# A change to a kernel

A Trainium2 kernel in raw Bass. Each change is traced through the code before it is run; then its result is given, and at the end why.

## The inputs

From the reference program:

~~~python
D_MODEL = 1024
BATCH = 1
SEQ = 256
DEPTH = 2
GRID_W = 64
CTX_LEN = 256
CHUNK = 64
SHORT_CONV = 3
GLA_HEADS = 4
GLA_DK = 128
GLA_DV = 256
GLA_GATE_RANK = 16
GLA_GATE_TAU = 16.0
SSD_HEADS = 16
SSD_HEADDIM = 64
SSD_STATE = 128
SSD_GROUPS = 2
DT_MIN = 0.001
DT_MAX = 0.1
CONF_CH = D_MODEL
CONF_KERNEL = 31
GDN_HEADS = 8
GDN_DK = 128
GDN_DV = 128
N_EXPERTS = 16
EC_CAPACITY = 2
EXPERT_FF = D_MODEL
GLA_QK = GLA_HEADS * GLA_DK
GLA_V = GLA_HEADS * GLA_DV
SSD_INNER = SSD_HEADS * SSD_HEADDIM
SSD_BC = SSD_GROUPS * SSD_STATE
GDN_QK = GDN_HEADS * GDN_DK
GDN_V = GDN_HEADS * GDN_DV
AB_SPLITS = (GLA_QK, GLA_QK, GLA_V, GLA_V, 2 * GLA_GATE_RANK, SSD_INNER, SSD_INNER, SSD_BC, SSD_BC, 2 * SSD_HEADS)
IN_AB = 2 * GLA_QK + 2 * GLA_V + 2 * GLA_GATE_RANK + 2 * SSD_INNER + 2 * SSD_BC + 2 * SSD_HEADS
AB_MIX = GLA_V + SSD_INNER
CD_SPLITS = (CONF_CH, CONF_CH, GDN_QK, GDN_QK, GDN_V, GDN_V, 2 * GDN_HEADS, 2 * GDN_HEADS)
CD_MIX = CONF_CH + GDN_V
~~~

The reference program's inputs, by name, type and shape:

~~~text
x: float32 [1, 256, 1024]
c: float32 [1, 1024]
ctx: float32 [1, 256, 1024]
c_ctx: float32 [1024]
mod_w: float32 [2, 1024, 6144]
mod_b: float32 [2, 6144]
norm1_g: float32 [2, 1024]
norm2_g: float32 [2, 1024]
ab_w_in: float32 [1, 1024, 5696]
ab_b_in: float32 [1, 5696]
ab_w_out: float32 [1, 2048, 1024]
ab_b_out: float32 [1, 1024]
gla_w_gate2: float32 [1, 2, 16, 512]
gla_b_gate2: float32 [1, 2, 512]
gla_norm_g: float32 [1, 1024]
ssd_conv_w: float32 [1, 3, 1536]
ssd_conv_b: float32 [1, 1536]
ssd_dt_bias: float32 [1, 2, 16]
ssd_a_log: float32 [1, 2, 16]
ssd_d: float32 [1, 16]
ssd_norm_g: float32 [1, 1024]
cd_w_in: float32 [1, 1024, 6176]
cd_b_in: float32 [1, 6176]
cd_w_out: float32 [1, 2048, 1024]
cd_b_out: float32 [1, 1024]
conf_dw_w: float32 [1, 31, 1024]
conf_dw_b: float32 [1, 1024]
conf_ln_g: float32 [1, 1024]
conf_ln_b: float32 [1, 1024]
gdn_conv_w: float32 [1, 3, 3072]
gdn_a_log: float32 [1, 2, 8]
gdn_dt_bias: float32 [1, 2, 8]
gdn_norm_g: float32 [1, 1024]
moe_router: float32 [2, 1024, 16]
moe_w1: float32 [2, 16, 1024, 1024]
moe_w3: float32 [2, 16, 1024, 1024]
moe_w2: float32 [2, 16, 1024, 1024]
final_norm_g: float32 [1024]
~~~

## The kernel

This version passes the check below. Parts that the changes do not touch are left out, as marked.

~~~python
from contextlib import ExitStack
import concourse.bass as bass
from concourse import mybir
ALU = mybir.AluOpType
ACT = mybir.ActivationFunctionType
F32 = mybir.dt.float32
I32 = mybir.dt.int32
BF16 = mybir.dt.bfloat16
AX = mybir.AxisListType
P = 128
D = 1024
KD = D // P
SEQ = 256
T = 2 * SEQ
# ... lines 15 to 17 left out
GH, GDV = 4, 256
# ... lines 19 to 42 left out
RING = 3
# ... lines 44 to 68 left out
    def mod(layer, r):
        return [(f"mod{layer}{r}", i, 1) for i in range(2)]
# ... lines 71 to 90 left out
        self.first, self.at, self.landed, self.place = {}, {}, [], []
# ... lines 92 to 98 left out
def hybrid_backbone(nc, A, out):
    rg = Ring()
    assert tuple(rg.place[rg.first[f"moe{layer}"]] % RING for layer in range(2)) == MOE_SLOT
    with ExitStack() as ctx:
# ... lines 103 to 108 left out
        ps = [bank01[:, 0, :], bank01[:, 1, :], bank23[:, 0, :], bank23[:, 1, :]] \
# ... lines 110 to 112 left out
        hT = sb("hT", [P, KD, T])
# ... lines 114 to 117 left out
        ones = sb("ones", [P, P])
# ... lines 119 to 122 left out
        small = sb("small", [P, T])
        rstd = sb("rstd", [P, T])
# ... lines 125 to 127 left out
        mrow = sb("mrow", [P, 512])
        dsk = sb("dsk", [P, SH])
        table = sb("table", [P, 1])
        def col(name, i=0, n=1):
            return cols[:, COL_AT[name] + i:COL_AT[name] + i + n]
        def mod(layer, part, k, s):
            return modT[:, layer, 2 * part + k // 4, k % 4, s:s + 1]
        with ExitStack() as st:
            mixA = sb("mixA", [P, 8, T], F32, st)
# ... lines 137 to 158 left out
            with ExitStack() as s2:
                zmix = sb("zmix", [P, 8, T], F32, s2)
                xs_t = sb("xs_t", [P, 8, NT, P], F32, s2)
                bmc = sb("bmc", [P, 2, T], F32, s2)
                cmc = sb("cmc", [P, 2, T], F32, s2)
                bm_t = sb("bm_t", [P, 2, NT, P], F32, s2)
                cpad = x[:, 0:3, :].rearrange("p a b -> p (a b)")[:, 0:4 * (SEQ + 2)].rearrange("p (a b c) -> p a b c", a=2, b=2)
                cacc = x[:, 4:6, :]
                s_in = sb("s_in", [P, 3, T], F32, s2)
                row1 = sb("row1", [P, T], F32, s2)
                sqb = sb("sqb", [P, T], F32, s2)
                dtT, acT, dtw, cdec, eal, albuf, nacT = [sb(f"ssd_g{i}", [P, NT, 64], F32, s2) for i in range(7)]
# ... lines 171 to 178 left out
                squared = [sqb[:, :], hT[:, 4, :], hT[:, 5, :], mrow[:, :]]
# ... lines 180 to 248 left out
        landed = [sem(f"landed{i}") for i in range(RING)]
        w_used = sem("w_used")
# ... lines 251 to 255 left out
        S = {}
        def sg(name):
            if name not in S:
                S[name] = sem(name)
            return S[name]
# ... lines 261 to 264 left out
        def slot(n):
            return ring[:, rg.place[n] % RING, :, :]
        def ring_quarters(layer, gi, q, n=1):
            at = ring_place(layer, gi, q) % (4 * RING)
            return ring[:, :, :, :].rearrange("p a b n -> p (a b) n")[:, at:at + n, :].rearrange("p b n -> p (b n)")
        def load_experts(sp, first, layer):
# ... lines 271 to 290 left out
            else:
# ... lines 292 to 308 left out
                sp.dma_start(hT[:, :, SEQ:T], part(RING, 2048, 2048).rearrange("p (k t) -> p k t", t=SEQ)).then_inc(spare_in, 16)
# ... lines 310 to 354 left out
        PLAN = {"gla": plan("gla", AB_GLA, GLA_KINDS, "ab_b", 0), "ssd": plan("ssd", AB_SSD, SSD_KINDS, "ab_b", len(AB_GLA)),
                "cd": plan("cd", CD_ALL, CD_KINDS, "cd_b", 0)}
        PAIRS = [PLAN["gla"][j:j + 2] for j in range(1, 17, 2)] + [PLAN["ssd"][j:j + 2] for j in range(0, 20, 2)]
        GLA_PAIRS = 8
        t_gla = g_v[:, :, :, :].rearrange("p a t c -> p (a t c)")
        t_ssd = [s_in[:, i // 2, SEQ * (i % 2):SEQ * (i % 2) + SEQ] for i in range(6)] \
            + [v[:, SEQ * i:SEQ * i + SEQ] for v in (row1, sqb, x[:, 6, :], x[:, 7, :]) for i in range(2)] \
            + [v[:, :, :].rearrange("p t r -> p (t r)") for v in (eal, nacT)]
        def mixed_h(u, n, k):
            return t_gla[:, 1024 * n + SEQ * k:1024 * n + SEQ * k + SEQ] if u < GLA_PAIRS else t_ssd[4 * n + k]
        def part(u, n):
            if u < GLA_PAIRS:
                return (e1, e3)[n // 2][:, SEQ * (n % 2):SEQ * (n % 2) + SEQ]
            return (dtT, acT, dtw, cdec)[n][:, :, :].rearrange("p t r -> p (t r)")
        def pair_banks(u):
            return [ps[(u + 1 + n) % 4][:, 0:SEQ] for n in (0, 3, 1, 2)]
        def summed(n):
            return 4 + n
        def copied(u, n):
            return (1 if u < GLA_PAIRS else 9) + 4 * u + n
        def mixed(u, n):
# ... lines 376 to 381 stand in the diff
            return (cacc2 if p["group"] >= rg.first["cd"] else cacc)[:, p["conv"] % 2, :]
        def turn_source(p):
            if p["kind"] == "bm":
                return bmc[:, p["i"], :]
            if p["how"] == "conv":
# ... lines 387 to 391 left out
        SSD_KV = {z: v for v, z in enumerate([-4, -2, 0, 2, 4, 6, 13, 15, 17, 19, 21, 23])}
        SSD_ACC = {z: v for v, z in enumerate([-2, 0, 2, 4, 6, 8, 16, 17, 19, 21, 23, 25])}
# ... lines 394 to 419 left out
        def _(sp):
            sp.dma_start(cols[:, :], A["cols"]).then_inc(consts_in, 16)
            sp.dma_start(x[:, :, :], A["xT"].rearrange("(k p) t -> p k t", p=P)).then_inc(consts_in, 16)
            for n, (stage, i, dmas) in enumerate(rg.groups):
# ... lines 424 to 427 left out
                if n >= RING:
                    sp.wait_ge(w_used, n - RING + 1)
                load_group(sp, n, stage, i)
            for half in range(2):
                sp.wait_ge(sg("out_ready"), half + 1)
                sp.dma_start(out.rearrange("(k p) t -> p k t", p=P)[:, 4 * half:4 * half + 4, :],
                             hT[:, 4 * half:4 * half + 4, SEQ:T]).then_inc(sg("out_written"), 16)
            sp.wait_ge(sg("out_written"), 32)
        @block.tensor
        def _(pe):
            mm = nc.tensor.matmul
            def group_in(n):
                pe.wait_ge(landed[n % RING], rg.landed[n])
# ... lines 441 to 501 left out
            def norm_sum(i, k, cw):
                pe.wait_ge(sg("norm_squared"), KD // 2 + 8 * (i - 1) + k + 1)
                for g in range(4):
                    last = mm(norm_bank(i)[32 * g:32 * g + 32, 0:cw // 4], ones[:, 0:32], hT[:, k, norm_tokens(cw, g)],
                              start=(k == 0), stop=(k == KD - 1), tile_position=(0, 32 * g))
                if k == KD - 1:
                    last.then_inc(sg("norm_sums"), 1)
# ... lines 509 to 516 left out
            def pair(u, hook):
                a, b = PAIRS[u]
                wa, wb = weights(a), weights(b)
                pa, pb, pc, pd = pair_banks(u)
                def product(to, w, k0, right, start):
                    for k in range(4):
                        last = mm(to, w[:, k0 + k, :], right(k), start=(start and k == 0), stop=(k == 3), skip_group_check=True)
                    last.then_inc(sg("prod_done"), 1)
# ... lines 525 to 696 left out
            def ssd():
# ... lines 698 to 735 left out
                def outputs(k, q):
# ... lines 737 to 742 left out
                    for n in range(3 * q, 3 * q + 3):
# ... lines 744 to 746 left out
                        for hp in range(2):
                            half = slice(64 * hp, 64 * hp + 64)
                            right = mats[(4 * k + 2 * hp + kind - 1) % 8][:, tiles[t]] if kind else dskI[:, 2 * k + hp, :]
                            last = mm(ps[k % 4][half, tiles[t]], xs_t[:, k, t, half], right, start=False, stop=True,
                                      skip_group_check=True, tile_position=(0, 64 * hp))
# ... lines 752 to 778 left out
            def gdn():
                tiles = [slice(t * P, (t + 1) * P) for t in range(NT)]
                half = [slice(0, 64), slice(64, 128)]
# ... lines 782 to 784 left out
                def level_r(p, l):
# ... lines 786 to 789 left out
                    for d in range(2):
                        for t in range(NT):
                            if l < 6:
                                for hf in ((0, 1), (1, 0))[d]:
                                    r = half[hf]
                                    last = mm(U4[r, d ^ hf, t, :], S[r, d, t, r], H[r, d ^ hf, t, :], start=True, stop=True,
                                              skip_group_check=True, tile_position=(64 * hf, 64 * hf))
                            else:
                                to, of = half[d], half[1 - d]
                                last = mm(U4[to, d, t, :], S[of, d, t, to], H[of, 1, t, :], start=True, stop=True,
                                          skip_group_check=True, tile_position=(64 - 64 * d, 64 * d))
                    last.then_inc(sg("gdn_R"), 1)
                def level_p(p, l):
# ... lines 803 to 810 left out
                    for d in range(2):
                        for t in range(NT):
                            if l < 6:
                                for hf in ((0, 1), (1, 0))[d]:
                                    r, v = half[hf], d ^ hf
                                    last = mm(P4[r, v, t, :], H[r, v, t, :], Rs[r, v, t, :], start=True, stop=True,
                                              skip_group_check=True, tile_position=(64 * hf, 64 * hf))
                            else:
                                r = half[d]
                                last = mm(P4[r, d, t, :], H[r, 0, t, :], Rs[r, d, t, :], start=True, stop=True,
                                          skip_group_check=True, tile_position=(64 * d, 64 * d))
# ... lines 822 to 990 left out
                    conformer_squares(it)
            def out_projection_cd():
                first = rg.first["cdout"]
                def chunk(c, k0):
                    if c % 4 == 0 and k0 == 0:
# ... lines 996 to 1002 stand in the diff
                        last = mm(ps[c % 4][:, SEQ:T], w[:, k, :], conf[:, k, :] if k < 8 else og[:, k - 8, :], start=(k == 0), stop=(k == 15))
                    if k0 == 8:
                        last.then_inc(sg("out_done"), 1)
                        if c % 4 == 3:
                            pe.drain().then_inc(w_used, 1)
                pe.wait_ge(sg("gdn_Y6"), KD)
                for c in range(3):
                    chunk(c, 0)
                for g in range(4):
                    pe.wait_ge(sg("head_normed"), GH + g + 1)
# ... lines 1013 to 1015 left out
                chunk(3, 0)
                pe.wait_ge(sg("head_mixed"), GH + 3)
                for c in range(4):
                    chunk(c, 8)
                for c in range(4, 8):
                    chunk(c, 0)
                    if c == 7:
                        for k in range(7):
                            norm_sum(3, k, SEQ)
# ... lines 1025 to 1061 stand in the diff
                    for half in range(2):
                        m = 2 * i + half + 8 * layer
                        if i >= 1:
                            pe.wait_ge(sg("htok_copied"), m - 1)
                        for k in range(4):
                            last = nc.tensor.transpose(ps[1 + half][:, k * P:(k + 1) * P],
                                                       hT[:, 4 * half + k, t * P:(t + 1) * P], ident[:, :])
# ... lines 1069 to 1074 left out
                for k in range(KD):
                    h_wait(pe, 2 * layer + 1, k)
                    for t in tiles:
                        last = mm(ps[0][32 * t:32 * t + 32, 0:P], router[:, k, :], hT[:, k, t * P:t * P + P],
# ... lines 1079 to 1098 left out
            def experts(layer, streams):
                first = rg.first[f"moe{layer}"]
                def gather(q, b):
                    if q >= Q or b >= 2 * len(streams):
                        return
                    half, s = b // len(streams), streams[b % len(streams)]
# ... lines 1105 to 1133 left out
                def product(q, gi, kh, lhs, banks):
                    g = 12 * q + gi
                    n = first + g
                    if g == 12 * (Q - 1):
                        pe.wait_ge(early_in, 32 * layer + 16)
                    if g == RING:
                        pe.wait_ge(spare_in, 192 if layer else 16)
                    for k in range(4):
                        if g == 12 * Q - 1 and k == 2:
                            pe.wait_ge(early_in, 32 * layer + 32)
                        if expert_loads(layer, g) and k == expert_loads(layer, g)[0][0]:
                            if g < RING:
                                pe.wait_ge(landed[n % RING], rg.landed[n])
                            else:
                                pe.wait_ge(stream[g % 4], stream_landed(layer, g))
                        for s in streams:
                            for j in range(4):
                                last = mm(ps[banks + s][32 * j:32 * j + 32, :], lhs[s][:, 4 * kh + k, 32 * j:32 * j + 32],
                                          piece(g, k, j), start=(kh == 0 and k == 0), stop=(kh == 1 and k == 3),
                                          tile_position=(0, 32 * j))
                        if k < 3:
                            last.then_inc(sg("quarter_used"), 1)
                    last.then_inc(w_used, 1)
# ... lines 1157 to 1178 left out
                def turn_gates(u):
                    if u >= 2 * len(streams):
                        return
                    s, half = streams[u // 2], u % 2
# ... lines 1183 to 1276 left out
        def _(act):
# ... lines 1278 to 1286 left out
            def norm(i, layer, which, cw):
# ... lines 1288 to 1300 left out
                for k in range(NORM_ACT if i else KD):
                    act.wait_ge(sg("norm_scaled"), 8 * i + k + 1)
                    for s in range(2):
                        if s == 0 and cw < T:
                            continue
                        cc = slice(s * SEQ, (s + 1) * SEQ)
# ... lines 1307 to 1329 left out
            def kq_squares(p):
                act.wait_ge(sg("turn_copied"), p["turn"] + 1)
                first, v = (0, k_t) if p["kind"] == "k" else (4, q_t)
# ... lines 1333 to 1335 left out
            def finish_conv(p, dest, conv_bias):
                c = p["conv"]
                act.wait_ge(sg("conv_done"), c + 1)
                to = conv_sum(p)[:, p["c0"]:T] if dest(p) is None else dest(p)
# ... lines 1340 to 1342 left out
            def copy_part(u, n):
                order, bank = ((1, 0), (3, 3), (4, 1), (5, 0))[n]
# ... lines 1345 to 1388 left out
            def project(made, dest, conv_bias=None, between=None):
                waiting = None
                for j, p in enumerate(made):
                    bank, c0 = ps[p["no"] % 4], p["c0"]
# ... lines 1393 to 1450 left out
            def gdn():
# ... lines 1452 to 1482 left out
                def keys(n, d):
# ... lines 1484 to 1486 left out
                    A_(kcs[n % 3][:, T * d:T * d + T], ps[4 + d], ACT.Copy).then_inc(sg("gdn_kc"), 1)
                def queries(n):
# ... lines 1489 to 1494 left out
                    A_(qc, ps[4][:, 0:SEQ], ACT.Copy).then_inc(sg("gdn_kc"), 1)
# ... lines 1496 to 1513 left out
                for it in range(-1, KD + 1):
# ... lines 1515 to 1542 left out
                        A_(rkq[:, 6:8, :], rkq[:, 6:8, :], ACT.Sqrt).then_inc(sg("root_out"), 1)
                    if it == KD - 1:
                        act.wait_ge(sg("root_in"), 6)
                        A_(rstd[:, 0:SEQ], rstd[:, 0:SEQ], ACT.Sqrt).then_inc(sg("root_out"), 1)
                for k in range(KD):
                    act.wait_ge(sg("conf_scaled"), k + 1)
# ... lines 1549 to 1564 stand in the diff
                    t = (NT - n) + m // 2
                    act.wait_ge(sg("htok_turned"), 8 * layer + m + 1)
                    A_(htok[:, t, 512 * (m % 2):512 * (m % 2) + 512], ps[1 + m % 2][:, :], ACT.Copy).then_inc(sg("htok_copied"), 1)
                    if m == 1:
                        act.wait_ge(sg("logits_shifted"), layer + 1)
                        A_(aff[:, NT - n:NT, :], aff[:, NT - n:NT, :], ACT.Exp).then_inc(sg("aff_exp"), 1)
            def experts(layer, streams):
                def gather(q, b):
                    if q >= Q or b >= 2 * len(streams):
                        return
                    half, s = b // len(streams), streams[b % len(streams)]
                    act.wait_ge(sg("gathered"), gathered(layer, streams, q, b) + 1)
                    A_(xg[q % 2][s][:, 4 * half:4 * half + 4, :], ps[(4, 7)[b % 2]].rearrange("p (k c) -> p k c", k=4),
                       ACT.Copy).then_inc(sg("moe_xg"), 1)
                def gate(q, hf):
                    n = 2 * (Q * layer + q) + hf
                    act.wait_ge(w_used, used(layer, q, 4 * hf + 1))
# ... lines 1582 to 1591 left out
                def result(q, hd):
                    act.wait_ge(w_used, used(layer, q, 10 + hd))
# ... lines 1594 to 1611 left out
                cc = slice(0 if 0 in streams else SEQ, T)
                A_(table[:, :], ones[:, 0:1], ACT.Sqrt)
                for dt in range(KD):
                    act.wait_ge(sg("moe_added"), 8 * (Q * layer + Q - 1) + dt + 1)
                    A_(hT[:, dt, cc], x[:, dt, cc], ACT.Square).then_inc(sg("norm_squared"), 1)
# ... lines 1617 to 1624 left out
            def ssd_gates():
# ... lines 1626 to 1629 left out
                A_(dtw[:, :, :], dtw[:, :, :], ACT.Exp).then_inc(sg("gate_exps"), 1)
                modulation(0, 2)
            def ssd():
# ... lines 1633 to 1643 left out
                def square(c):
                    act.wait_ge(sg("ssd_gated"), c + 1)
                    if c >= 4:
                        act.wait_ge(sg("ssd_sums"), c - 3)
                    A_(squared[c % 4], zmix[:, c, :], ACT.Square).then_inc(sg("ssd_squares"), 1)
                def root(g):
                    act.wait_ge(sg("root_in"), g + 2)
                    A_(rstd[:, :], rstd[:, :], ACT.Sqrt).then_inc(sg("root_out"), 1)
# ... lines 1652 to 1657 left out
            def gla():
                def save(h):
                    act.wait_ge(sg("gla_o"), 2 * h + 2)
                    A_(g_q[:, h, :], ps[6][:, :], ACT.Copy)
                    A_(g_k[:, h, :], ps[7][:, :], ACT.Copy).then_inc(sg("gla_saved"), 1)
# ... lines 1663 to 1668 left out
                def turned(n):
# ... lines 1670 to 1673 left out
                    A_(kdt, src, ACT.Copy).then_inc(sg("gla_kdt"), 1)
# ... lines 1675 to 1690 left out
            def dest(p):
# ... lines 1692 to 1695 left out
                if p["how"] == "conv" and (p["kind"] == "xs" or p["group"] >= rg.first["cd"]):
                    return None
                return {"q": g_q, "k": g_k, "r": mixA, "z": zmix, "bm": bmc, "cm": cmc}[p["kind"]][:, p["i"], :]
            def ssd_conv_bias(p):
                return col("ssd_cb", {"xs": 0, "bm": 8, "cm": 10}[p["kind"]] + p["i"])
# ... lines 1701 to 1709 left out
            modulation(0, 1)
            act.dma_start(router[:, :, :], A["router"][0]).then_inc(sg("router_in"), 16)
            act.wait_ge(sg("conv_pads"), 1)
            project_ssd(dest, ssd_conv_bias)
            ssd_gates()
# ... lines 1715 to 1721 stand in the diff
            experts(0, (0, 1))
            norm(2, 1, 0, T)
            act.wait_ge(sg("cd_consts"), 1)
            project(PLAN["cd"], dest, lambda p: 0.0, between=gate_softplus)
            act.wait_ge(sg("glu_done"), KD)
# ... lines 1727 to 1729 left out
            out_projection(1, (1,))
# ... lines 1731 to 1735 left out
        def _(dve):
# ... lines 1737 to 1748 left out
            def squares(cw):
                for k in range(KD // 2, KD):
                    xk = x[:, k, T - cw:T]
                    V.tensor_tensor(hT[:, k, T - cw:T], xk, xk, ALU.mult).then_inc(sg("norm_squares2"), 1)
            def inverse_root(i, cw):
                n = cw // 4
                dve.wait_ge(sg("norm_sums"), i + 1)
                V.tensor_scalar(rstd[:, 0:n], norm_bank(i)[:, 0:n], 1.0 / D, 1e-6, ALU.mult, ALU.add).then_inc(sg("norm_ms"), 1)
                dve.wait_ge(sg("norm_root"), i + 1)
                V.reciprocal(rstd[:, 0:n], rstd[:, 0:n]).then_inc(sg("norm_inverse"), 1)
                dve.wait_ge(sg("norm_spread"), i + 1)
            def norm(i, cw):
# ... lines 1761 to 1764 left out
                for k in range(KD):
                    V.tensor_tensor(hT[:, k, c0:T], x[:, k, c0:T], norm_bank(i)[:, 0:cw], ALU.mult).then_inc(sg("norm_scaled"), 1)
# ... lines 1767 to 1771 left out
                for k in range(NORM_ACT, KD):
                    for s in range(c0 // SEQ, 2):
                        cc = slice(s * SEQ, (s + 1) * SEQ)
# ... lines 1775 to 1778 left out
            def gla_gap(n):
# ... lines 1780 to 1784 left out
                V.tensor_tensor(K1[d].rearrange("p (c j) -> p c j", j=CH), g3[:, :, edge:edge + 1].broadcast_to([P, NC, CH]),
                                g3, ALU.subtract).then_inc(sg("gla_gap"), 1)
# ... lines 1787 to 1812 left out
            def mix_h():
                c, l, lo, hi = slice(0, SEQ), slice(SEQ, T), slice(0, 4), slice(4, 8)
                t1, t2, t4, t3 = [t_gla[:, 1024 * n:1024 * n + 1024].rearrange("p (k t) -> p k t", t=SEQ) for n in range(4)]
                dve.wait_ge(sg("h_ready"), KD)
                for to, a, b in ((t1, hT[:, lo, l], hT[:, lo, c]), (t2, hT[:, hi, l], t1), (t4, hT[:, hi, c], t2), (t3, hT[:, hi, l], hT[:, lo, l])):
                    V.tensor_tensor(to, a, b, ALU.subtract).then_inc(sg("pair_out"), 1)
                    dve.drain()
            def pair_sum(u, n, dest):
                a, b = PAIRS[u]
                p, s, bank, order, c = ((a, 0, 2, 2, 0), (a, 1, 1, 6, 3), (b, 1, 0, 7, 2), (b, 0, 0, 7, 1))[n]
# ... lines 1823 to 1825 left out
                to = conv_pad(p)[:, s, 1:SEQ + 1] if p["how"] == "conv" else dest(p)[:, SEQ * s:SEQ * s + SEQ]
# ... lines 1827 to 1862 left out
            def convolve(p, taps):
# ... lines 1864 to 1869 left out
                to = conv_sum(p)[:, p["c0"]:T].rearrange("p (s t) -> p s t", t=SEQ)
# ... lines 1871 to 1970 left out
            def gdn():
                tiles = [slice(t * P, (t + 1) * P) for t in range(NT)]
                half = [slice(0, 64), slice(64, 128)]
# ... lines 1974 to 2053 left out
                def conformer_center(it, ks):
                    if it == KD - 1:
                        for k in ks:
                            V.tensor_tensor(conf[:, k, :], conf[:, k, :], rstd[:, 0:SEQ], ALU.subtract).then_inc(sg("conf_centered"), 1)
                def conformer_spread(it):
                    if it == KD - 1:
                        dve.wait_ge(sg("conf_sums"), 2)
                        V.tensor_scalar(rstd[:, 0:SEQ], ps[5][:, 0:SEQ], 1.0 / D, 1e-5, ALU.mult, ALU.add).then_inc(sg("root_in"), 1)
# ... lines 2062 to 2066 left out
                def conformer_scale(it, ks):
                    if it == KD:
                        for k in ks:
                            V.tensor_tensor(conf[:, k, :], conf[:, k, :], rstd[:, 0:SEQ], ALU.mult).then_inc(sg("conf_scaled"), 1)
# ... lines 2071 to 2116 left out
                for g in range(4):
                    dve.wait_ge(sg("head_turned"), GH + g + 1)
                    for e in range(2):
                        h = 2 * g + e
                        V.scalar_tensor_tensor(og[:, h, :], ps[4 + g][:, 256 * e:256 * e + 256], col("gdn_g", h), og[:, h, :], ALU.mult, ALU.mult)
                dve.drain().then_inc(sg("head_mixed"), 1)
            def final():
                inverse_root(4, SEQ)
                for k in range(KD):
# ... lines 2126 to 2140 stand in the diff
                    V.tensor_tensor(hT[:, c, cc], x[:, c, cc], x[:, c, cc], ALU.mult).then_inc(sg("norm_squared"), 1)
                dve.drain().then_inc(sg("x_ready"), 1)
            def route(layer, streams):
                n = 2 * len(streams)
                tl = slice(NT - n, NT)
                def over_experts(v):
# ... lines 2147 to 2155 left out
                V.tensor_tensor(aff[:, tl, :], lg, over_experts(rowst[:, 0, tl]), ALU.subtract).then_inc(sg("logits_shifted"), 1)
# ... lines 2157 to 2198 left out
                for i, s in enumerate(streams):
                    for half in range(2):
                        dve.wait_ge(sg("gates_turned"), 4 * layer + 2 * i + half + 1)
                        V.tensor_copy(gateT[:, s, 2 * half:2 * half + 2, :], ps[5 + half][:, :].rearrange("p (q t) -> p q t", q=2)).then_inc(sg("gates_copied"), 1)
                dve.drain().then_inc(sg("routed"), 1)
            def experts(layer, streams):
                def hidden(q, hf):
                    dve.wait_ge(w_used, used(layer, q, 4 * hf + 3))
# ... lines 2207 to 2210 left out
                def add(q, steps):
                    if q < 0:
                        return
                    for dt in steps:
                        dve.wait_ge(sg("moe_sum"), 8 * (Q * layer + q) + dt + 1)
                        for s in streams:
                            cc = slice(s * SEQ, (s + 1) * SEQ)
# ... lines 2218 to 2259 left out
            def ssd_sums():
# ... lines 2261 to 2313 left out
                    V.tensor_tensor(zmix[:, c, :], zmix[:, c, :], ps[c % 4], ALU.mult).then_inc(sg("ssd_gated"), 1)
# ... lines 2315 to 2338 left out
            def gla():
# ... lines 2340 to 2362 left out
                dve.wait_ge(sg("head_squares"), GH)
# ... lines 2364 to 2372 left out
                for h in range(GH):
                    dve.wait_ge(sg("head_turned"), h + 1)
                    for e in range(2):
                        c = 2 * h + e
                        last = V.scalar_tensor_tensor(mixA[:, c, :], ps[2 * (h % 2) + e][:, :], col("gla_g", c), mixA[:, c, :], ALU.mult, ALU.mult)
                    last.then_inc(sg("head_mixed"), 1)
            def dest(p):
                if p["group"] >= rg.first["cd"]:
                    return {"v": v_t, "q": q_t, "k": k_t}[p["kind"]][:, p["i"], :, :]
                return {"xs": xs_t, "bm": bm_t}[p["kind"]][:, p["i"], :, :]
            def cd_taps(p):
                return [col("gdn_cw", 24 * w + 8 * "qkv".index(p["kind"]) + p["i"]) for w in range(3)]
            def ssd_taps(p):
                return [col("ssd_cw", 12 * w + {"xs": 0, "bm": 8, "cm": 10}[p["kind"]] + p["i"]) for w in range(3)]
# ... lines 2387 to 2389 left out
            project_gla()
            gla()
            modulation(0, 1)
            V.memset(cpad[:, :, :, 0:1], 0.0)
            V.memset(cpad[:, :, :, SEQ + 1:SEQ + 2], 0.0)
            dve.drain().then_inc(sg("conv_pads"), 1)
# ... lines 2396 to 2402 stand in the diff
            norm(2, T)
            dve.wait_ge(sg("cd_consts"), 1)
            project(PLAN["cd"], dest, cd_taps, between=gate_softplus)
            dve.drain()
            gdn()
            out_projection(1, (1,), "cd_bout")
# ... lines 2409 to 2413 left out
        def _(pool):
# ... lines 2415 to 2417 left out
            G.memset(ones[:, :], 1.0)
# ... lines 2419 to 2441 left out
            def mix_weights(u):
                wa, wb = [weights(p) for p in PAIRS[u]]
                a11, a12, a21, a22 = wa[:, 0:4, :], wa[:, 4:8, :], wb[:, 0:4, :], wb[:, 4:8, :]
                pool.wait_ge(sg("prod_done"), 7 * u + 1)
                G.tensor_tensor(a11, a11, a21, ALU.subtract).then_inc(sg("weights_mixed"), 1)
                pool.drain()
                G.tensor_tensor(a21, a21, a22, ALU.add).then_inc(sg("weights_mixed"), 1)
                pool.wait_ge(sg("prod_done"), 7 * u + 3)
                pool.drain()
                G.tensor_tensor(a22, a22, a11, ALU.subtract).then_inc(sg("weights_mixed"), 1)
                pool.drain()
                G.tensor_tensor(a12, a12, a22, ALU.subtract).then_inc(sg("weights_mixed"), 1)
            def mix_h():
                c, l = slice(0, SEQ), slice(SEQ, T)
                t1, t2, t4, t3 = [t_ssd[4 * n:4 * n + 4] for n in range(4)]
                pool.wait_ge(sg("gla_o"), 2 * GH)
                for to, a, b in ((t1, [hT[:, k, l] for k in range(4)], [hT[:, k, c] for k in range(4)]),
                                 (t2, [hT[:, 4 + k, l] for k in range(4)], t1), (t4, [hT[:, 4 + k, c] for k in range(4)], t2),
                                 (t3, [hT[:, 4 + k, l] for k in range(4)], [hT[:, k, l] for k in range(4)])):
# ... lines 2461 to 2466 stand in the diff
                    if p["how"] == "token":
                        pool.wait_ge(sg("proj_evacuated"), p["no"] + 1)
                        e = slice(4 * (p["i"] // NT), 4 * (p["i"] // NT) + 4)
                        v = g_v[:, e, p["i"] % NT, :]
                        G.tensor_tensor(v, v, vbias[:, e, :], ALU.add).then_inc(sg("weights_mixed"), 1)
            def ssd():
# ... lines 2473 to 2478 left out
                for v, (g, d, i) in enumerate(SSD_ITEMS):
# ... lines 2480 to 2484 left out
                    if v >= 2:
                        pool.wait_ge(sg("kv"), 2 * GH + v - 1)
# ... lines 2487 to 2489 left out
            def gdn_masks():
# ... lines 2491 to 2504 left out
                for l in range(6):
# ... lines 2506 to 2517 left out
                    to = pmask[:, max(l - 1, 0), :]
# ... lines 2519 to 2534 left out
            def gdn():
                pool.wait_ge(sg("x_ready"), 2)
# ... lines 2537 to 2542 left out
                pool.wait_ge(w_used, rg.at["cd", 48] + 1)
# ... lines 2544 to 2553 left out
                def values(p, d):
# ... lines 2555 to 2558 left out
                    to = v1t[p % 2].rearrange("p (t c) -> p t c", c=P) if d else v_t[:, p, :, :]
# ... lines 2560 to 2597 left out
                    near_blocks(p)
                    decayed_queries(n)
            for u in range(GLA_PAIRS):
                mix_weights(u)
            gla_values()
            mix_h()
# ... lines 2604 to 2609 stand in the diff
    def put(name, vec, at=0):
        v = np.asarray(vec).reshape(-1, P).T
        got[:, COL_AT[name] + at:COL_AT[name] + at + v.shape[1]] = v
    def tiles(vec, order, place):
        for j, (kind, i) in enumerate(order):
            if kind != "small":
# ... lines 2616 to 2671 left out
    for gi, (name, half, kh) in enumerate(MOE_ORDER):
# ... lines 2673 to 2710 left out
~~~

## The check

Each version is built for the chip and then run in the instruction-level simulator with its race detector on. The run must end, and the outputs must be finite and agree with the reference within bounds. A version can fail by a data race, a semaphore race, a deadlock, NaN or inf, wrong values, a read of memory that it has not written, or a refusal by the build. The simulator fills memory that was never written with NaN and refuses most reads of bytes that still belong to an earlier tile. The race detector takes semaphore waits and drains, with what follows from them, as order. Queue order serves between TensorE's matmuls and transposes, except in the row-tile case below; on another engine it does not order a compute instruction's write after an earlier compute instruction's read, whatever the distance. It also counts as data races, when nothing orders them, two engines on one PSUM bank and 32-partition quadrant, reads included; two matmuls from different row tiles of one tiling mode into one bank and quadrant; and two Pool instructions in which different Q7 cores both read or both write the same 16 partitions, the cores being counted from each operand's start partition. A wait on an engine's compute instruction covers its earlier compute instructions. Most reads of SBUF or PSUM bytes last written under another tensor's name are refused, padding included.

## Change 1, to the kernel above

~~~diff
--- before.py
+++ after.py
@@ -376,6 +376,33 @@
             return (0 if u < GLA_PAIRS else 12) + 4 * u + n
         def weights(p):
             return slot(p["group"]).rearrange("p a (b k c) -> p (a b) k c", b=2, k=KD)[:, p["place"]]
+        OUT_ORDER = [(v, n) for v in range(2) for n in (1, 5)] + [(v, n) for v in range(2) for n in (2, 6, 4, 3, 7)] \
+            + [(v, n) for v in (2, 3) for n in (1, 5, 2, 6, 4, 3, 7)]
+        def out_product(v, n):
+            return 7 * len(PAIRS) + OUT_ORDER.index((v, n)) + 1
+        def out_summed(v, n):
+            return summed(4 * len(PAIRS)) + 3 + 4 * v + n
+        def out_banks(v):
+            return [ps[b][:, 0:SEQ] for b in (2 * (v % 2), 2 * (v % 2) + 1, 5, 6)]
+        def out_part(v, n):
+            if n in (1, 5):
+                return (small if n == 1 else sqb)[:, SEQ * (v % 2):SEQ * (v % 2) + SEQ]
+            return nacT[:, :, :].rearrange("p t r -> p (t r)") if n == 4 else mrow[:, 0:SEQ]
+        COPIES = [(0, 1), (0, 5), (1, 1), (1, 5)] + [(v, n) for v in range(2) for n in (6, 4)] \
+            + [(v, n) for v in (2, 3) for n in (1, 5, 6, 4)]
+        OUT_MIX = [(0, 1), (1, 1), (0, 0), (0, 2), (1, 2), (0, 4), (0, 3), (1, 4), (1, 3), (2, 1), (2, 2), (2, 4), (2, 3),
+                   (3, 1), (3, 2), (3, 4), (3, 3)]
+        def out_mixed(v, n):
+            return mixed(len(PAIRS), 0) + OUT_MIX.index((v, n)) + 1
+        mixed_out = {1: [bmc[:, i, SEQ * j:SEQ * j + SEQ] for i in range(2) for j in range(2)]
+                     + [cmc[:, i, SEQ * j:SEQ * j + SEQ] for i in range(2) for j in range(2)],
+                     2: [bm_t[:, i, :, :].rearrange("p t c -> p (t c)")[:, SEQ * j:SEQ * j + SEQ] for i in range(2) for j in range(2)]
+                     + [v[:, SEQ * j:SEQ * j + SEQ] for v in (s_in[:, 2, :], row1[:, :]) for j in range(2)],
+                     4: [rstd[:, SEQ * j:SEQ * j + SEQ] for j in range(2)]
+                     + [v[:, :, :].rearrange("p t r -> p (t r)") for v in (dtT, acT, dtw, cdec, eal, albuf)],
+                     3: [mixA[:, k, SEQ:T] for k in range(8)]}
+        def out_weights(c):
+            return slot(rg.first["about"] + c // 4)[:, c % 4, :].rearrange("p (k c) -> p k c", k=16)
         def conv_pad(p):
             return (cpad2 if p["group"] >= rg.first["cd"] else cpad)[:, p["conv"] % 2]
         def conv_sum(p):
@@ -996,7 +1023,7 @@
                         group_in(first + c // 4)
                     w = slot(first + c // 4)[:, c % 4, :].rearrange("p (k c) -> p k c", k=16)
                     if k0 == 0 and c >= 4:
-                        pe.wait_ge(sg("out_scaled"), 8 + c - 3)
+                        pe.wait_ge(sg("out_copied"), len(COPIES) + c - 3)
                     for k in range(k0, k0 + 8):
                         if c == 0 and k < 8:
                             pe.wait_ge(sg("conf_done"), k + 1)
@@ -1025,37 +1052,59 @@
                     chunk(c, 8)
                 norm_sum(3, 7, SEQ)
             def out_projection_ab():
-                first = rg.first["about"]
-                def chunk(c, k0):
-                    if c % 4 == 0 and k0 == 0:
-                        group_in(first + c // 4)
-                    w = slot(first + c // 4)[:, c % 4, :].rearrange("p (k c) -> p k c", k=16)
-                    if k0 == 0:
-                        pe.wait_ge(sg("ssd_gated"), min(8, c + 5))
-                        if c >= 4:
-                            pe.wait_ge(sg("out_scaled"), c - 3)
-                    for k in range(k0, k0 + 8):
-                        if c == 0 and k in (8, 12):
-                            pe.wait_ge(sg("head_mixed"), GH + k // 4 - 1)
-                        last = mm(ps[c % 4], w[:, k, :], (mixA if k < 8 else zmix)[:, k % 8, :], start=(k == 0), stop=(k == 15))
-                    if k0 == 8:
-                        last.then_inc(sg("out_done"), 1)
-                        if c % 4 == 3:
-                            pe.drain().then_inc(w_used, 1)
-                chunk(0, 0)
-                pe.wait_ge(sg("ssd_squares"), 8)
-                mm(ps[4], ones[:, :], squared[3], start=False, stop=True).then_inc(sg("ssd_sums"), 1)
-                for c in range(1, 4):
-                    chunk(c, 0)
-                for c in range(4):
-                    chunk(c, 8)
-                for c in range(4, 8):
-                    chunk(c, 0)
-                    if c == 7:
-                        for k in range(7):
+                def product(v, n):
+                    bank, half, k0, right, start = {1: (0, 0, 0, [mixA[:, k, 0:SEQ] for k in range(8)], True),
+                                                    5: (1, 1, 0, mixed_out[1], True),
+                                                    2: (2, 0, 8, [zmix[:, k, 0:SEQ] for k in range(8)], True),
+                                                    6: (0, 0, 0, mixed_out[2], False),
+                                                    4: (3, 1, 8, mixed_out[4], True),
+                                                    3: (1, 0, 8, [zmix[:, k, SEQ:T] for k in range(8)], False),
+                                                    7: (0, 1, 8, mixed_out[3], False)}[n]
+                    if n == 1:
+                        group_in(rg.first["about"] + v // 2)
+                        if v < 2:
+                            pe.wait_ge(sg("ssd_gated"), 5 + 2 * v)
+                        else:
+                            pe.wait_ge(sg("pair_out"), out_summed(v - 2, 4))
+                    if n == 5:
+                        if v < 2:
+                            pe.wait_ge(sg("ssd_gated"), 6 + 2 * v)
+                        pe.wait_ge(sg("weights_mixed"), out_mixed(0, 0) if v < 2 else out_mixed(v, 1))
+                    if n == 2 and v:
+                        pe.wait_ge(sg("pair_out"), out_summed(v - 1, 1))
+                    if n == 6:
+                        pe.wait_ge(sg("out_copied"), COPIES.index((v, 1)) + 1)
+                        pe.wait_ge(sg("weights_mixed"), out_mixed(v, 2))
+                        pe.wait_ge(sg("pair_out"), out_summed(0, 0) - 2)
+                    if n == 4:
+                        if v:
+                            pe.wait_ge(sg("out_copied"), COPIES.index((v - 1, 4)) + 1)
+                        pe.wait_ge(sg("pair_out"), out_summed(0, 0) - 1)
+                    if n == 3:
+                        pe.wait_ge(sg("out_copied"), COPIES.index((v, 5)) + 1)
+                        pe.wait_ge(sg("weights_mixed"), out_mixed(v, 4))
+                    if n == 7:
+                        pe.wait_ge(sg("out_copied"), COPIES.index((v, 6)) + 1)
+                        pe.wait_ge(sg("weights_mixed"), out_mixed(v, 3))
+                        pe.wait_ge(sg("pair_out"), out_summed(0, 0))
+                    w = out_weights(2 * v + half)
+                    for k in range(8):
+                        if v == 0 and n == 2 and k in (0, 4):
+                            pe.wait_ge(sg("head_mixed"), GH + 1 + k // 4)
+                        last = mm(out_banks(v)[bank], w[:, k0 + k, :], right[k], start=(start and k == 0), stop=(k == 7), skip_group_check=True)
+                    last.then_inc(sg("prod_done"), 1)
+                for v, n in OUT_ORDER:
+                    product(v, n)
+                    if (v, n) == (0, 1):
+                        pe.wait_ge(sg("ssd_squares"), 8)
+                        mm(ps[4], ones[:, :], squared[3], start=False, stop=True).then_inc(sg("ssd_sums"), 1)
+                    if n == 7 and v % 2:
+                        pe.drain().then_inc(w_used, 1)
+                    if (v, n) == (3, 4):
+                        for k in range(6):
                             norm_sum(1, k, T)
-                    chunk(c, 8)
-                norm_sum(1, 7, T)
+                for k in (6, 7):
+                    norm_sum(1, k, T)
             def route(layer, streams):
                 tiles = [t for t in range(NT) if t // 2 in streams]
                 def turn_tokens(i, t):
@@ -1549,16 +1598,22 @@
                     A_(conf[:, k, :], conf[:, k, :], ACT.Silu, bias=col("conf_bb", k), scale=col("conf_g", k)).then_inc(sg("conf_done"), 1)
                 act.wait_ge(sg("root_in"), 7)
                 A_(onr[:, :, :], onr[:, :, :], ACT.Sqrt).then_inc(sg("root_out"), 1)
+            def out_projection_ab():
+                for v, n in COPIES:
+                    act.wait_ge(sg("prod_done"), out_product(v, n))
+                    if v >= 2 or v and n not in (1, 5):
+                        act.wait_ge(sg("pair_out"), out_summed(v - (2 if n in (1, 5) else 1), 4))
+                    A_(out_part(v, n), out_banks(v)[{1: 0, 5: 1, 6: 0, 4: 3}[n]], ACT.Copy).then_inc(sg("out_copied"), 1)
             def out_projection(layer, streams):
-                act.wait_ge(sg("out_bias"), layer + 1)
+                act.wait_ge(sg("out_bias"), 1)
                 for c in range(8):
-                    act.wait_ge(sg("out_done"), 8 * layer + c + 1)
-                    if 8 * layer + c >= 2:
-                        act.wait_ge(sg("out_added"), 8 * layer + c - 1)
+                    act.wait_ge(sg("out_done"), c + 1)
+                    if c >= 2:
+                        act.wait_ge(sg("out_added"), c - 1)
                     for s in streams:
                         cc = slice(s * SEQ, (s + 1) * SEQ)
                         last = A_(out_scaled_at(layer, c)[:, cc], ps[c % 4][:, cc], ACT.Identity, bias=gbias[:, c, s:s + 1], scale=mod(layer, 2, c, s))
-                    last.then_inc(sg("out_scaled"), 1)
+                    last.then_inc(sg("out_copied"), 1)
             def route(layer, streams):
                 n = 2 * len(streams)
                 for m in range(2 * n):
@@ -1715,7 +1770,7 @@
             ssd()
             act.wait_ge(sg("head_mixed"), GH + 2)
             act.dma_start(x[:, :, :], A["xT"].rearrange("(k p) t -> p k t", p=P)).then_inc(sg("x_again"), 16)
-            out_projection(0, (0, 1))
+            out_projection_ab()
             norm(1, 0, 1, T)
             modulation(1, 0)
             route(0, (0, 1))
@@ -2126,15 +2181,45 @@
                     V.scalar_tensor_tensor(hT[:, k, SEQ:T], x[:, k, SEQ:T], col("final", k), norm_bank(4)[:, 0:SEQ], ALU.mult, ALU.mult)
                     if k % 4 == 3:
                         dve.drain().then_inc(sg("out_ready"), 1)
+            def out_projection_ab():
+                def mix(to, a, b):
+                    return V.tensor_tensor(to, a, b, ALU.subtract)
+                lat, ctx_ = slice(SEQ, T), slice(0, SEQ)
+                dve.drain()
+                dve.wait_ge(sg("weights_mixed"), out_mixed(0, 0))
+                t1 = [v[:, :, :].rearrange("p a (b t) -> p (a b) t", t=SEQ) for v in (bmc, cmc)]
+                t2 = bm_t[:, :, :, :].rearrange("p a (b t) c -> p (a b) (t c)", b=2)
+                mix(t2, zmix[:, 0:4, lat], t1[0])
+                for j, v in enumerate((s_in[:, 2, :], row1[:, :])):
+                    mix(v.rearrange("p (a t) -> p a t", t=SEQ), zmix[:, 4 + 2 * j:6 + 2 * j, lat], t1[1][:, 2 * j:2 * j + 2, :])
+                dve.drain().then_inc(sg("pair_out"), 1)
+                for k in range(8):
+                    mix(mixed_out[4][k], zmix[:, k, ctx_], mixed_out[2][k])
+                dve.drain().then_inc(sg("pair_out"), 1)
+                mix(mixA[:, :, lat], zmix[:, :, lat], mixA[:, :, lat])
+                dve.drain().then_inc(sg("pair_out"), 1)
+                dve.wait_ge(sg("x_again"), 16)
+                for v in range(4):
+                    for n, (half, s, bank, product, copy) in enumerate(((0, 0, 2, 2, 1), (0, 1, 1, 3, 6), (1, 1, 0, 7, 5), (1, 0, 0, 7, 4))):
+                        c, cc = 2 * v + half, slice(SEQ * s, SEQ * s + SEQ)
+                        y = s_in[:, n // 2, SEQ * (n % 2):SEQ * (n % 2) + SEQ]
+                        dve.wait_ge(sg("prod_done"), out_product(v, product))
+                        dve.wait_ge(sg("out_copied"), COPIES.index((v, copy)) + 1)
+                        V.scalar_tensor_tensor(y, out_banks(v)[bank], col("ab_bout", c), out_part(v, copy), ALU.add, ALU.add).then_inc(sg("pair_out"), 1)
+                        dve.drain()
+                        V.scalar_tensor_tensor(x[:, c, cc], y, mod(0, 2, c, s), x[:, c, cc], ALU.mult, ALU.add)
+                        dve.drain()
+                        last = V.tensor_tensor(hT[:, c, cc], x[:, c, cc], x[:, c, cc], ALU.mult)
+                        if n % 2:
+                            last.then_inc(sg("norm_squared"), 1)
+                dve.drain().then_inc(sg("x_ready"), 1)
             def out_projection(layer, streams, bias):
                 for s in streams:
                     for h in range(2):
                         last = V.tensor_tensor(gbias[:, 4 * h:4 * h + 4, s], modT[:, layer, 4 + h, :, s], col(bias, 4 * h, 4), ALU.mult)
                 last.then_inc(sg("out_bias"), 1)
-                if layer == 0:
-                    dve.wait_ge(sg("x_again"), 16)
                 for c in range(8):
-                    dve.wait_ge(sg("out_scaled"), 8 * layer + c + 1)
+                    dve.wait_ge(sg("out_copied"), len(COPIES) + c + 1)
                     cc = slice(0 if 0 in streams else SEQ, T)
                     last = V.tensor_tensor(x[:, c, cc], x[:, c, cc], out_scaled_at(layer, c)[:, cc], ALU.add).then_inc(sg("out_added"), 1)
                     dve.drain()
@@ -2396,7 +2481,7 @@
             project_ssd(dest, ssd_taps)
             ssd_gates()
             ssd()
-            out_projection(0, (0, 1), "ab_bout")
+            out_projection_ab()
             norm(1, T)
             route(0, (0, 1))
             experts(0, (0, 1))
@@ -2461,6 +2546,31 @@
                     for k in range(4):
                         last = G.tensor_tensor(to[k], a[k], b[k], ALU.subtract)
                     pool.drain().then_inc(sg("weights_mixed"), 1)
+            def mix_out():
+                for v, n in OUT_MIX:
+                    wa, wb = out_weights(2 * v), out_weights(2 * v + 1)
+                    a11, a12, a21, a22 = wa[:, 0:8, :], wa[:, 8:16, :], wb[:, 0:8, :], wb[:, 8:16, :]
+                    if n == 0:
+                        pool.wait_ge(sg("ssd_y"), 8)
+                        pool.wait_ge(sg("ssd_gated"), 8)
+                        for i, to in enumerate((bmc, cmc)):
+                            m = mixA[:, 4 * i:4 * i + 4, :]
+                            last = G.tensor_tensor(to[:, :, :].rearrange("p a (b t) -> p (a b) t", t=SEQ), m[:, :, SEQ:T], m[:, :, 0:SEQ], ALU.subtract)
+                    elif n == 1:
+                        pool.wait_ge(landed[(rg.first["about"] + v // 2) % RING], rg.landed[rg.first["about"] + v // 2])
+                        last = G.tensor_tensor(a21, a21, a22, ALU.add)
+                    elif n == 2:
+                        pool.wait_ge(sg("prod_done"), out_product(v, 1))
+                        pool.drain()
+                        last = G.tensor_tensor(a11, a21, a11, ALU.subtract)
+                    elif n == 4:
+                        pool.wait_ge(sg("prod_done"), out_product(v, 2))
+                        pool.drain()
+                        last = G.tensor_tensor(a12, a12, a11, ALU.subtract)
+                    else:
+                        pool.wait_ge(sg("prod_done"), out_product(v, 4))
+                        last = G.tensor_tensor(a22, a22, a11, ALU.subtract)
+                    last.then_inc(sg("weights_mixed"), 1)
             def gla_values():
                 pool.wait_ge(consts_in, 80)
                 for p in PLAN["gla"]:
@@ -2604,6 +2714,7 @@
             for u in range(GLA_PAIRS, len(PAIRS)):
                 mix_weights(u)
             ssd()
+            mix_out()
             gdn()
 def pack_columns(np, a):
     got = np.zeros((P, NCOLS), np.float32)
~~~

### Trace

1. Hunks in order.
- Helpers: `OUT_ORDER` (28 products), `COPIES` (16), `OUT_MIX` (17), banks 0–3, 5 and 6, parts in `small`, `sqb`, `nacT`, `mrow`, mixed inputs in `bmc`, `cmc`, `bm_t`, `s_in`, `row1`, `rstd`, the gate tiles and `mixA`.
- TensorE `cd` projection: `out_scaled` becomes `out_copied` at 16+c−3.
- TensorE `out_projection_ab`: seven products per chunk pair, on `prod_done`, `w_used`, `norm_sum`.
- ScalarE: 16 PSUM copies; layer 1 counts for `out_bias`, `out_done`, `out_added` rebased.
- VectorE: three mixes, 16 sums, `pair_out`, `norm_squared`, `x_ready`.
- Pool: `mix_out` on `weights_mixed`. Three hunks change calls only.

2. Algebra. Let b11, b12 be the `mixA` context and latent halves, b21, b22 those of `zmix`. Pool forms S1=a21+a22, S2=S1−a11 (in a11), S4=a12−S2, and a22−S2=a11−a21=S3. Inputs: T1=b12−b11, T2=b22−T1, `mixed_out[4]`=b21−T2, T3=b22−b12. Bank 0 holds P1, then P1+S2·T2=U2, then U2+S3·T3=U3. Bank 1 holds S1·T1=P5, then P5+S4·b22.
- n=0: a12·b21+P1 = C11.
- n=1: P5+S4·b22+U2 = C12.
- n=2: U3+P5 = C22.
- n=3: U3+a22·(b21−T2) = C21.
These are the Winograd identities. `(sum+bias)*mod + x` equals the old scale with `gbias`. Index k=2i+j of `mixed_out[1]` and `[2]` matches the "(a b)" views, each 256 wide; `dtT` is 4×64=256.

3. Counter bases. `len(PAIRS)`=18. `prod_done`: 126, so (0,1)=127 and (3,7)=154. `weights_mixed`: 12+72=84, which is 32 GLA mixes, 12 between, and 40 SSD mixes; `out_mixed(0,0)`=87. `pair_out`: `summed(72)`=76, the three drains give 77, 78, 79, and `out_summed(0,0)`=79. So −2 is T2, −1 is `mixed_out[4]`, 0 is T3, as products 6, 4 and 7 need. Sum n of pair v gives 79+4v+n+1. The increments inside `pair_sum` and the product calls inside `pair` are left out. `out_copied`: 16, then layer 1 chunk c gives 17+c, which VectorE waits for; TensorE at c=4 waits 17, the copy of `ps[0]`. `out_bias`, `out_done` and `out_added` now start from zero in layer 1, matching 1, c+1, c−1. `w_used` still gains two, `norm_squared` eight, `x_ready` one.

4. Is a weight overwritten under a reader? a11 is written after `out_product(v, 1)`, a12 after `(v, 2)`, a22 after `(v, 4)`: each is the only product on the original block. Product 5 waits 87 for v<2, covering (0,1) and (1,1) at 85 and 86, or `out_mixed(v, 1)`. Products 6, 3 and 7 wait for mixes 2, 4 and 3. Mix 3 has no drain and reads a11, but `OUT_MIX` puts (v,4) with its `pool.drain()` between (v,2) and (v,3) for all v. The slot reload follows `w_used` after product 7, itself behind mix (v,3). All Pool operands start at partition 0 and lie in SBUF.

5. PSUM. The Trainium skill, "PSUM — Partial Sum Buffer", forbids two engines on one bank and quadrant, and says a first matmul clears the written-bits of its whole bank only, on the quadrants it writes.
- First writes to banks 0, 1, 2, 3 wait `ssd_gated` 5, 6, 7, 8, the reads of `ps[c % 4]` for c=4..7.
- Products 6, 7 and 3 wait for copies (v,1), (v,6), (v,5). VectorE reads bank 0 after product 7 and bank 1 after product 3, hence after those copies.
- v=2 reuses banks 0 and 1 after `out_summed(0, 4)`=83; v=3 after 87.
- Bank 5: product (v,2) waits `out_summed(v-1, 1)`; at v=0, `head_mixed` GH+1 covers VectorE and `ssd_squares` 8 covers ScalarE.
- Bank 6: product (v,4) waits copy (v−1,4).
- No `start=True` lands in bank 0 or 1 of a pair between its accumulations.
- `norm_bank(1)` is left out, so its distance from banks 5 and 6 is not printed.
Each sum has a single PSUM input and an fp32 SBUF output.

6. Reused SBUF tiles; each is written under its own name before the new read.
- `mrow` and `sqb` are `squared[3]` and `squared[0]`. Their last TensorE reader is the `ssd_sums` matmul, issued before product (0,5). Copy (0,5) waits 128 and copy (0,6) waits 132, both later.
- `small` half 0 is written by copy (0,1) after 127, and by (2,1) after `pair_out` 83. `mrow` and `nacT` for v≥1 wait `out_summed(v-1, 4)`. Earlier readers of `small` and `nacT` are in omitted lines.
- `bmc`, `cmc`: Pool waits `ssd_y` 8 and `ssd_gated` 8, which also order the `mixA` read after its VectorE writes.
- `bm_t`, `s_in`, `row1`, `rstd`, gate tiles: VectorE drains, then waits 87, inheriting `ssd_y` 8 and Pool's earlier work.
- `mixA` latent half: Pool's read is 87; products before T3 read only `0:SEQ`.
- `rstd` is last read by product (3,4); `inverse_root` writes it after `norm_sums`, a later TensorE increment.
- `y` and `x`: a drain separates write, read and square, and `x_again` is awaited first. `y` takes `s_in` rows 0–1, T2 row 2.

7. Is there a cycle? TensorE (0,1) needs `ssd_gated` 5 only, then issues the `ssd_sums` matmul that VectorE's `ssd()` needs. (0,5) needs Pool 87, which needs `ssd_gated` 8 and no product. (0,2) needs `head_mixed`; ScalarE starts copying after `head_mixed` GH+2, which depends on no copy. (0,6) needs copy 1, mix (0,2) after 127, and 77. Pool (1,2) needs 129, (0,4) needs 131, (0,3) needs 133, each issued before the product that waits for it. (1,2) needs sum 80, from 131 and copy 1. Copy (1,6) needs 83, from product (0,7)=135 and copies up to 6, all earlier. Pool (2,1) follows (1,3), which needs 138; product (2,5) comes later. `norm_sum(1, 0..5)` after (3,4) needs `norm_squared` up to 10, from pair 2, whose products ended at 147. Increments fall on n=1 and n=3, completing chunks 2v and 2v+1 in order. Every wait points backward.

8. Removed waits. The old `head_mixed` and `ssd_squares` waits survive. Later TensorE writes to these banks follow `norm_sum(1, 7)`, which waits `norm_squared` 12, behind every sum and every copy. No allocation is added.

9. Weighing. The algebra, counts and printed orderings hold, and no fault follows from the printed lines. What remains open is `norm_bank(1)` and omitted readers of the reused tiles, either of which would show as a data race. The riskiest new access is Pool's overwrite of `bmc` and `cmc`, closed by `pool.wait_ge(sg("ssd_y"), 8)` and `pool.wait_ge(sg("ssd_gated"), 8)`. The version is expected to pass.

Verdict before the run: it passes the check (chance of passing: 70 in 100).

### Result

The version passed the check. It also gave the right result on a Trainium2 chip.

## Why change 1 passed

A near version failed with a data race:

~~~text
RaceCondition: Single-core race (core 0)
READ(bmc) without proper synchronization with prior op WRITE(bmc) which is Pool instruction #137, but this READ is only synchronized with Pool instructions through #135.
Prior Instruction I-14379 :  PL TensorTensor wait:S[ssd_gated]>=8 out=[dt.float32@bmc_set:[[1024, 128], [1, 1024]]] in=[dt.float32@mixA_set+256:[[4096, 128], [512, 4], [1, 256]], dt.float32@mixA_set:[[4096, 128], [512, 4], [1, 256]]] op=AluOpType.subtract 
[cut]
~~~

From that version to this one:

~~~diff
--- before.py
+++ after.py
@@ -1070,5 +1070,5 @@
                         if v < 2:
                             pe.wait_ge(sg("ssd_gated"), 6 + 2 * v)
-                        pe.wait_ge(sg("weights_mixed"), out_mixed(v, 1))
+                        pe.wait_ge(sg("weights_mixed"), out_mixed(0, 0) if v < 2 else out_mixed(v, 1))
                     if n == 2 and v:
                         pe.wait_ge(sg("pair_out"), out_summed(v - 1, 1))
~~~

The place where the near version broke is product 5, which reads `mixed_out[1]`, the halves of `bmc` and `cmc` that Pool fills in step (0, 0) of `mix_out`. `OUT_MIX` begins `(0, 1), (1, 1), (0, 0)`, so that fill is the third `weights_mixed` increment of `mix_out`, after the two weight sums. The near version waited only for `out_mixed(v, 1)`, the first increment for v=0 and the second for v=1, and neither covers the fill. The message shows this: the prior write is the Pool subtract into `bmc` from `mixA`, instruction #137, and the read is synchronized only through #135, likely the (0, 1) sum. The reader is cut from the message; it is likely the first matmul of product (0, 5).

The passing line is `pe.wait_ge(sg("weights_mixed"), out_mixed(0, 0) if v < 2 else out_mixed(v, 1))`. The increment sits on the `cmc` subtract and, by the check's rule that a wait on an engine's compute instruction covers its earlier compute instructions, also covers the `bmc` write and both weight sums. For v≥2, `(2, 1)` and `(3, 1)` stand later in `OUT_MIX` than `(0, 0)`, so the plain wait suffices. The rule comes from the check and the message: a cross-engine read needs a wait that reaches the writer. The near version on a chip: not run.

The trace in hindsight. Step 4 met the deciding wait, "Product 5 waits 87 for v<2", but justified it by the weight sums at 85 and 86 and did not say that 87 is the fill of `bmc` and `cmc` which product 5 reads. Step 9 ranked Pool's overwrite of those tiles as riskiest; the near version broke on the read side. Two details are false, neither deciding: step 7 says product (0,1) needs `ssd_gated` 5 only, but it also waits in `group_in` for its weights to land; step 6 names the `ssd_sums` matmul as the last TensorE reader of both `mrow` and `sqb`, but that matmul reads `squared[3]`, which is `mrow`, and the TensorE reader of `squared[0]` in `sqb` is not printed. Steps 3, 5 and 6 rested on left-out lines: the product calls inside `pair`, the `pair_sum` increments, `norm_bank(1)`, earlier readers of `small` and `nacT`. The pass settles these for the check, and the chip run gave the right result.

To carry over. Where one semaphore counts an engine's steps in a hand-written order list, map each operand of a consumer, weights and moving input alike, to its writer's position in the list, and check that the awaited count is at least the latest of them.
